# A change to a kernel

A Trainium2 kernel in raw Bass. Each change is traced through the code before it is run; then its result is given, and at the end why.

## The inputs

From the reference program:

~~~python
D_MODEL = 1024
BATCH = 1
SEQ = 256
DEPTH = 2
DEC_BATCH = 8
DEC_SEQ = 1
PAST_LEN = 2048
PAGE_SIZE = 128
D_CONV = D_MODEL
CONV_W = 3
N_HEADS = 4
D_MLSTM = 2 * D_MODEL
DV = D_MLSTM // N_HEADS
DK = DV // 2
D_QK = N_HEADS * DK
CHUNK = 64
D_FF = 2816
EPS = 1e-6
IN_SIZES = (D_CONV, D_CONV, D_CONV, D_QK, D_QK, D_MLSTM, D_MLSTM, N_HEADS, N_HEADS, D_MODEL, D_MODEL)
IN_COLS = 3 * D_CONV + 2 * D_QK + 2 * D_MLSTM + 2 * N_HEADS + 2 * D_MODEL
kernel_name = 'gated_conv_mlstm_macaron_step'
_drawn_inputs = setup_inputs
def setup_inputs(seed: int = 0) -> dict:
    key = jax.random.key(seed)
    ks = jax.random.split(key, 24)
    nrm = lambda k, shp, s: jax.random.normal(k, shp, jnp.float32) * s
    gain = lambda k, shp: 1.0 + 0.05 * jax.random.normal(k, shp, jnp.float32)
    return {
        'x_prompt': nrm(ks[0], (BATCH, SEQ, D_MODEL), 1.0),
        'x_sample': nrm(ks[1], (DEC_BATCH, DEC_SEQ, D_MODEL), 1.0),
        'state_conv': nrm(ks[2], (DEPTH, DEC_BATCH, CONV_W - 1, D_CONV), 1.0),
        'state_mlstm_c': nrm(ks[3], (DEPTH, DEC_BATCH, N_HEADS, DK, DV), 1.0),
        'state_mlstm_n': nrm(ks[4], (DEPTH, DEC_BATCH, N_HEADS, DK), 1.0),
        'state_mlstm_m': nrm(ks[5], (DEPTH, DEC_BATCH, N_HEADS), 1.0),
        'g_ffn1': gain(ks[6], (DEPTH, D_MODEL)),
        'w_ffn1_gu': nrm(ks[7], (DEPTH, D_MODEL, 2 * D_FF), D_MODEL ** -0.5),
        'w_ffn1_down': nrm(ks[8], (DEPTH, D_FF, D_MODEL), D_FF ** -0.5),
        'g_mix': gain(ks[9], (DEPTH, D_MODEL)),
        'w_in': nrm(ks[10], (DEPTH, D_MODEL, IN_COLS), D_MODEL ** -0.5),
        'w_conv': nrm(ks[11], (DEPTH, CONV_W, D_CONV), CONV_W ** -0.5),
        'b_igate': nrm(ks[12], (DEPTH, N_HEADS), 0.1),
        'b_fgate': jnp.linspace(3.0, 6.0, N_HEADS, dtype=jnp.float32) + nrm(ks[13], (DEPTH, N_HEADS), 0.1),
        'g_head': gain(ks[14], (DEPTH, D_MLSTM)),
        'w_proj_a': nrm(ks[15], (DEPTH, D_CONV, D_MODEL), D_CONV ** -0.5),
        'w_proj_b': nrm(ks[16], (DEPTH, D_MLSTM, D_MODEL), D_MLSTM ** -0.5),
        'w_out': nrm(ks[17], (DEPTH, D_MODEL, D_MODEL), D_MODEL ** -0.5),
        'g_ffn2': gain(ks[18], (DEPTH, D_MODEL)),
        'w_ffn2_gu': nrm(ks[19], (DEPTH, D_MODEL, 2 * D_FF), D_MODEL ** -0.5),
        'w_ffn2_down': nrm(ks[20], (DEPTH, D_FF, D_MODEL), D_FF ** -0.5),
        'g_final': gain(ks[21], (D_MODEL,)),
    }
def setup_inputs(seed=0):
    import zlib
    import numpy as np
    out = dict(_drawn_inputs(seed))
    spreads = {}
    factors = {'g_head': 2.923}
    for name, (base, spread) in spreads.items():
        noise = np.random.default_rng([zlib.crc32(name.encode()), seed]).standard_normal(out[name].shape)
        drawn = base * np.exp(spread * noise) if base else spread * noise
        out[name] = __import__('jax').numpy.asarray(drawn.astype(out[name].dtype))
    for name, factor in factors.items():
        out[name] = (out[name] * factor).astype(out[name].dtype)
    return out
~~~

## The kernel

This version passes the check below. Parts that the changes do not touch are left out, as marked.

~~~python
import concourse.bass as bass
from concourse import mybir
from contextlib import ExitStack
F32 = mybir.dt.float32
F32R = mybir.dt.float32r
ACT = mybir.ActivationFunctionType
ALU = mybir.AluOpType
P = 128
DEPTH = 2
D = 1024
NP, NS = 256, 8
T = NP + NS
H, DK, DV = 4, 256, 512
# ... lines 14 to 17 left out
VT_TILES = H * DV // P
VPH = DV // P
KPH = DK // P
# ... lines 21 to 29 left out
FFN_CHUNKS = C_DOWN + DOWN_CHUNKS * DOWN_GROUPS
FFN_GROUPS = 2 * FFN_PAIRS + DOWN_GROUPS
UNIT_GROUPS = D // GW
C_IN = FFN_CHUNKS
# ... lines 34 to 38 left out
G_IN = FFN_GROUPS
# ... lines 40 to 51 left out
ORDER_G = {name: G_IN + UNIT_GROUPS * n for n, name in enumerate(["q", "k", "v0", "v1", "gc", "xa", "gb", "o0", "o1", "ga", "gm"])}
# ... lines 53 to 56 left out
def build_program(nc, x_prompt, x_sample, state_conv, state_c, state_n, state_m, g_ffn1, w_gu1, w_dn1,
                  g_mix, w_in, w_conv, b_i, b_f, g_head, w_pa, w_pb, w_out, g_ffn2, w_gu2, w_dn2, g_final,
                  y_prompt, y_sample, conv_p, c_p, n_p, m_p, conv_s, c_s, n_s, m_s):
    with ExitStack() as ctx:
        def sb(name, shape, dt=F32):
            return ctx.enter_context(nc.sbuf_tensor(name, shape, dt))
        def sem(name):
            return ctx.enter_context(nc.semaphore(name))
# ... lines 65 to 74 left out
        VH = sb("v_heads", [P, VT_TILES, T])
        k_tok = sb("k_tokens", [P, 2, H * DK])
        v_tok = sb("v_tokens", [P, 2, H * DV])
# ... lines 78 to 89 left out
        stage = sb("stage", [P, 2, DV])
        ident = sb("identity", [P, P])
        ones = sb("ones", [P, P])
        causal = sb("causal_limit", [P, NP])
        eps = sb("eps", [P, 1])
# ... lines 95 to 115 left out
        np_col = sb("n_prompt_columns", [P, H * KPH])
        head_den = sb("head_denominators", [P, 2, H])
        head_ms = sb("head_square_columns", [P, 2, H])
# ... lines 119 to 121 left out
        diag = [t[:, :, :].rearrange("p a t -> p (a t)")[:, 0:4 * P].rearrange("p (s t) -> p s t", s=4) for t in (sq_sum, sq)]
        n_out = act_tmp[0:NS * H, 0, 0:DK]
        np_row = act_tmp[0:H * KPH, 1, 0:P]
        h_s = val2[:, 0, 0:P].rearrange("p (h v b) -> p h v b", h=H, v=VPH)
        h_sq = val2[:, 1, 0:P].rearrange("p (h v b) -> p h v b", h=H, v=VPH)
# ... lines 127 to 136 left out
        conv_rows = VH[0:2 * NS, 0:4, :].rearrange("p a t -> p (a t)")[:, 0:D]
        aw = VH[0:H, 12:15, 0:NP]
        rstd_sq = sq_sum[:, 0:1, :]
        rstd_2 = rstd[:, :].rearrange("p (a t) -> p a t", a=1).broadcast_to([P, 2, T])
        aw_t = small[:, SM_AW:SM_S].rearrange("p (kind st h) -> p kind st h", kind=3, st=2)
        s_bc = small[:, SM_S:SM_N].rearrange("p (h kind b) -> p h kind b", h=H, kind=3)
        n_t = small[:, SM_N:SM_CV].rearrange("p (kt b h) -> p kt b h", kt=KPH, b=NS)
        cv_t = small[:, SM_CV:SM_END].rearrange("p (t b j) -> p t b j", t=KT, b=NS)
        x_rows = VH[:, 0:8, :].rearrange("p a t -> p (a t)")[:, 0:2 * D].rearrange("p (s d) -> p s d", s=2)
        xs_rows = VH[0:NS, 8:12, :].rearrange("p a t -> p (a t)")[:, 0:D]
        par_rows = k_tok[:, 0, 0:P]
        gf_rows = k_tok[0:KT, 1, 0:P]
        y_rows = VH[:, 0:12, :].rearrange("p a t -> p (a t)")[:, 0:3 * D].rearrange("p (s d) -> p s d", s=3)
        ps = ctx.enter_context(nc.psum_tensor("psum", [P, 8, 512], F32))
        pair = [ps[:, 0:2, 0:T], ps[:, 2:4, 0:T]]
        V_BANK, S_BANK, T_BANK = 4, 5, 6
        num_s = ps[:, S_BANK, 0:P].rearrange("p (h v b) -> p h v b", h=H, v=VPH)
        den_s = ps[:, S_BANK, P:P + H * NS]
# ... lines 155 to 162 stand in the diff
        chunk_done = sem("chunk_done")
        pair_free = [sem("pair0_free"), sem("pair1_free")]
        const_ready = sem("const_ready")
# ... lines 166 to 202 left out
        av_read = sem("av_read")
        columns_done = sem("columns_done")
        columns_read = sem("columns_read")
        head_root = sem("head_root")
        diag_ready = sem("diag_ready")
        factors_done = sem("factors_done")
        cp_done = sem("c_prompt_done")
        cp_copied = sem("c_prompt_copied")
        np_done = sem("n_prompt_done")
        np_copied = sem("n_prompt_copied")
        npt_done = sem("n_prompt_transposed")
        npt_copied = sem("n_prompt_rows_copied")
        tail_done = sem("tail_transposed")
        tail_copied = sem("tail_copied")
        c_loaded = [sem(f"c_loaded{i}") for i in range(6)]
        c_stored = [sem(f"c_stored{i}") for i in range(6)]
# ... lines 219 to 221 left out
        num_done = sem("sample_num_done")
# ... lines 223 to 231 left out
        stage_stored = [sem("stage_stored0"), sem("stage_stored1")]
# ... lines 233 to 237 left out
        STAGE_STORES = H + 1
        PREP_LOADS = 3 + DEPTH * 5 + 3
        block = ctx.enter_context(nc.Block())
        def own_step(eng):
            eng.sem_inc(passed, 1)
        @block.sync
        def _(sp):
            def load(l, c, slot, dst, src):
                sp.wait_ge(split_lo, l * CHUNKS + c + 1)
                own_step(sp)
                sp.dma_start(dst, src).then_inc(w_loaded[slot], 16)
            def rows_of(w, l, k0, n, col):
                return w[bass.ds(l, 1), k0 * P:(k0 + n) * P, bass.ds(col, GW)].rearrange(
# ... lines 251 to 253 left out
            def ffn(l, base, w_gu, w_dn):
                with sp.Fori(0, FFN_PAIRS) as i:
# ... lines 256 to 264 left out
            def unit(l, c0, col):
                for j in range(8):
                    load(l, c0 + j, j % SLOTS, to(j % SLOTS), rows_of(w_in, l, CK * (j % 2), CK, col + GW * (j // 2)))
# ... lines 268 to 289 left out
        def _(pool):
# ... lines 291 to 298 left out
            pool.memset(eps[:, :], EPS).then_inc(const_ready, 1)
            for s in (chunk_done, *pair_free, *tr_free, *c_stored, *stage_stored, n_stored, m_stored, c_new, b_ready):
                pool.sem_inc(s, 1)
            with pool.Fori(0, DEPTH) as l:
# ... lines 303 to 306 left out
                pool.wait_ge(chunk_done, 1 + l * CHUNKS + C_IN)
                own_step(pool)
                pool.memset(v_rows[:, :].bitcast(F32), 0.0).then_inc(v_zero, 1)
                def load_c(n, s, stores, b, h):
                    pool.wait_ge(num_done, l * (NS * H) + (n + (1 if s < 2 else -1)))
# ... lines 312 to 316 left out
                pool.wait_ge(cp_copied, l * (2 * H) + 2 * H)
# ... lines 318 to 324 left out
        def act_split(act, l, c, slot):
            act.wait_ge(w_loaded[slot], l * (16 * CHUNKS // SLOTS) + (c - slot) * 4 + 16)
            act.activation(hi[slot][:, :], raw[slot][:, :], ACT.Copy).then_inc(split_hi, 1)
# ... lines 328 to 339 left out
        def _(act):
# ... lines 341 to 371 left out
            def norm_root_of(l, n):
                act.wait_ge(norm_sum, l * NORMS + (n + 1))
                act.activation(rstd[:, :], ps[:, 7, 0:T], ACT.Sqrt, bias=eps[:, 0:1], scale=1.0 / D).then_inc(norm_root, 1)
            def ffn(l, which, c0, g0, norm, off):
                def pair_of(i, first):
# ... lines 377 to 384 left out
                    act.activation(G_h[:, bass.ds(i * 2, 2), :], val[:, :, :], ACT.Copy).then_inc(hidden_hi, 1)
# ... lines 386 to 400 left out
            with act.Fori(0, DEPTH) as l:
                def l1(c=0):
                    return l + (1 + c)
                act.wait_ge(chunk_done, 1 + l * CHUNKS)
                act.dma_start(n_old[:, :], state_n[bass.ds(l, 1)].rearrange("a b h k -> (a b h) k")).then_inc(small_loaded, 16)
                act.dma_start(m_old[:, :], state_m[bass.ds(l, 1)].rearrange("a b h -> h (a b)"), allow_slow_non_contiguous=True).then_inc(small_loaded, 16)
                act.wait_ge(prep_tr, 4)
                act.dma_start(conv_rows, state_conv[bass.ds(l, 1)].rearrange("a b j d -> (a b j) d")).then_inc(small_loaded, 16)
                act.dma_start(wg[:, :, :], w_in[bass.ds(l, 1), :, GATE_COL:GATE_COL + 2 * H].rearrange(
                    "a (k p) n -> p (a k) n", p=P)).then_inc(small_loaded, 16)
                act.dma_start(conv_s[bass.ds(l, 1), :, 0, :], state_conv[bass.ds(l, 1), :, 1, :]).then_inc(small_loaded, 16)
# ... lines 412 to 414 left out
                act.wait_ge(wg_zero, l1())
# ... lines 416 to 421 left out
                def unit(c0, evac, sample=lambda g, s: None, last=lambda g: None):
                    for g in range(4):
                        for j in range(2):
                            sample(g, j)
                            ahead(l, c0 + 2 * g + j, 2 * g + j)
                        if evac:
                            evac(g)
                        last(g)
                def gate_part(g):
                    if g == 1:
                        act.wait_ge(gate_exp_in, l1())
                        act.activation(gate_ex, gate_na, ACT.Exp)
                        act.drain()
                        act.activation(gate_ln, gate_ex, ACT.Ln, bias=ones[0:H, 0:1]).then_inc(gate_log, 1)
                    if g == 3:
                        act.wait_ge(gate_rows, l1())
                        act.activation(aw[:, 1, :], aw[:, 0, :], ACT.Exp, bias=rows[:, 0, NP - 1:NP])
                        act.activation(aw[:, 2, :], rows[:, 1, :], ACT.Exp, scale=-1.0)
                        act.activation(s_rows[:, :, :], s_rows[:, :, :], ACT.Exp).then_inc(gate_exps, 1)
                        act.dma_start(m_p[bass.ds(l, 1), 0, :].rearrange("a h -> h a"), rows[:, 1, NP - 1:NP],
                                      allow_slow_non_contiguous=True).then_inc(m_stored, 16)
                        act.dma_start(m_s[bass.ds(l, 1)].rearrange("a b h -> h (a b)"), m_new[:, :],
                                      allow_slow_non_contiguous=True).then_inc(m_stored, 16)
                unit(C_IN, None, lambda g, j: norm_root_of(l, 1) if (g, j) == (0, 1) else None)
                unit(C_IN + 8, None, last=gate_part)
                with act.Fori(0, 2) as i:
                    unit(i * 8 + (C_IN + 16), None)
                def scale_c(n, s, stores, b, h):
                    act.wait_ge(c_loaded[s], l * (16 * PER_SLOT[s]) + (stores * 16 + 16))
                    act.activation(C[s][:, :, :], C[s][:, :, :], ACT.Copy,
                                   scale=s_bc[:, bass.ds(h, 1), 0, b:b + 1].rearrange("p a c -> p (a c)")).then_inc(c_scaled, 1)
                def store_c(n, s, b, h):
                    act.wait_ge(c_new, 1 + l * (NS * H) + (n + 1))
                    act.dma_start(c_s[bass.ds(l, 1), b, bass.ds(h, 1)].rearrange("x y (kt p) v -> p (x y kt) v", p=P),
                                  C[s][:, :, :]).then_inc(c_stored[s], 16)
                def samples(i, n0):
                    h = i + (n0 - 12) // 4
                    def step(g, j):
                        if j == 0:
                            scale_c(i * 4 + (n0 + g), 2 + g, h, g, h)
                    return step, lambda g: store_c(i * 4 + (n0 + g), 2 + g, g, h)
                def token_copy(t):
                    act.wait_ge(tr_done, l * 16 + (t + 1))
                    act.activation(token_dst(t), ps[:, T_BANK + t % 2, :], ACT.Copy).then_inc(tr_free[t % 2], 1)
                def v_row_hi(t):
                    act.wait_ge(v_zero, l1())
                    act.wait_ge(tr_done, l * 16 + (t + 1))
                    act.activation(v_rows[0:NS, (t - 12) * 512:(t - 11) * 512], ps[0:NS, T_BANK + t % 2, :],
                                   ACT.Copy).then_inc(v_hi, 1)
                def head_exps(h):
                    act.wait_ge(decay_arg, l * H + (h + 1))
                    act.activation(decay, decay, ACT.Exp).then_inc(decay_ready, 1)
# ... lines 474 to 486 stand in the diff
                def l1_last(i):
                    for j in range(2):
                        for n in l1_states(i, j):
                            store_c(n, n % 2, 4 + n // H, n % H)
                    if i < 3:
                        for t in range(4 * i, 4 * i + 4):
                            token_copy(t)
# ... lines 494 to 499 stand in the diff
                        head_square((i - 4) // 2)
                unit(C_IN + 32, None, last=l1_last)
                unit(C_IN + 40, None, lambda g, j: l1_state(4 + g, j), lambda g: l1_last(4 + g))
                unit(C_IN + 48, None, lambda g, j: l1_state(8 + g, j), lambda g: l1_last(8 + g))
                act.wait_ge(n_out_ready, l1())
# ... lines 505 to 523 stand in the diff
                act.dma_start(conv_p[bass.ds(l, 1), 0].rearrange("a r d -> (a r) d"),
                              stage[0:2, :, :].rearrange("p a b -> p (a b)")).then_inc(stage_stored[0], 16)
                act.dma_start(conv_s[bass.ds(l, 1), :, 1, :].rearrange("a b d -> (a b) d"),
                              stage[2:2 + NS, :, :].rearrange("p a b -> p (a b)")).then_inc(stage_stored[1], 16)
                act.wait_ge(n_stored, 1 + l * (16 * (H + 1)) + 16 * (H + 1))
                act.sem_inc(n_read, 1)
# ... lines 530 to 536 stand in the diff
                with act.Fori(0, 2) as i:
                    for x in range(2):
                        scale_c(i * 2 + (28 + x), x, i + 6, NS - 1, i * 2 + x)
                        for j in range(2):
                            ahead(l, i * 4 + (C_PA + 2 * x + j), 2 * x + j)
                        store_c(i * 2 + (28 + x), x, NS - 1, i * 2 + x)
                act.wait_ge(hs_sum, l1())
                act.activation(r_den[:, :, :], den_s, ACT.Sqrt, bias=eps[:, 0:1], scale=1.0 / DV).then_inc(hs_root, 1)
                with act.Fori(0, 4) as i:
# ... lines 546 to 561 left out
            for s in range(2):
                act.wait_ge(stage_stored[s], 1 + DEPTH * 16 * STAGE_STORES)
# ... lines 564 to 567 left out
        def _(dve):
# ... lines 569 to 625 left out
            dve.memset(ones[:, :], 1.0).then_inc(split_lo, SLOTS)
            dve.wait_ge(const_ready, 1)
            TT(pick[:, :], ident[:, 0:NS], ident[:, 32:32 + NS], ALU.add).then_inc(prep_copied, 1)
# ... lines 629 to 641 left out
            with dve.Fori(0, DEPTH) as l:
                def l1(c=0):
                    return l + (1 + c)
# ... lines 645 to 647 left out
                dve.wait_ge(wg_hi, l1())
# ... lines 649 to 653 left out
                def unit(c0, evac, sample=lambda g, s: None, last=lambda g: None):
                    for g in range(4):
                        for j in range(2):
                            sample(g, j)
                            ahead(l, c0 + 2 * g + j, 2 * g + j)
                        if evac:
                            wait_group(l, c0 + 2 * g + 2)
                            evac(g)
                        last(g)
# ... lines 663 to 666 left out
                def gate_part(g):
                    if g == 0:
                        dve.wait_ge(gates_done, l1())
# ... lines 670 to 678 left out
                    if g == 1:
                        dve.wait_ge(gate_log, l1())
# ... lines 681 to 705 left out
                dve.wait_ge(small_done, l1())
                dve.tensor_copy(small[:, :], ps[:, T_BANK, 0:SM_END]).then_inc(small_copied, 1)
                dve.drain()
                for p in range(2):
                    dve.wait_ge(pair_free[p], 1 + l * (GROUPS // 2) + (ORDER_G["v0"] // 2))
# ... lines 711 to 722 left out
                with dve.Fori(0, 2) as i:
                    unit(i * 8 + (C_IN + 16), scaled(lambda g: VH[:, bass.ds(i * 8 + 2 * g, 2), :]))
                def sample_state(n, s, b, h):
                    dve.wait_ge(c_scaled, l * (NS * H) + (n + 1))
                    dve.wait_ge(vbc_done, l * (NS * H) + (n + 1))
                    for kt in range(KPH):
                        w = wk_s[:, bass.ds(h, 1), kt, b:b + 1].rearrange("p a c -> p (a c)")
                        ins = STT(C[s][:, kt, :], ps[:, V_BANK, :], w, C[s][:, kt, :], ALU.mult, ALU.add)
                    ins.then_inc(c_new, 1)
                def samples(i, n0):
                    return lambda g, j: sample_state(i * 4 + (n0 + g), 2 + g, g, i + (n0 - 12) // 4) if j == 0 else None
# ... lines 734 to 736 left out
                def v_row_lo(t):
                    dve.wait_ge(v_hi, l * 4 + (t - 11))
                    cols = slice((t - 12) * 512, (t - 11) * 512)
                    TT(v_rows[32:32 + NS, cols], ps[0:NS, T_BANK + t % 2, :], v_rows[0:NS, cols].bitcast(F32),
                       ALU.subtract).then_inc(tr_free[t % 2], 1)
                def head_decay(h):
                    dve.wait_ge(score_done, l * H + (h + 1))
                    STT(decay[:, 0:NP], ps[:, T_BANK + 1, 0:NP], aw_t[:, 0, 0, h:h + 1], causal[:, :], ALU.add, ALU.min)
                    STT(decay[:, NP:NP + P], ps[:, T_BANK + 1, P:NP], aw_t[:, 0, 1, h:h + 1], causal[:, 0:P],
                        ALU.add, ALU.min).then_inc(decay_arg, 1)
                    for st in range(2):
                        kk = k_tok[:, st, h * DK:(h + 1) * DK]
                        TS(kk, kk, aw_t[:, 1, st, h:h + 1], None, ALU.mult)
                    dve.wait_ge(decay_ready, l * H + (h + 1))
                    STT(score, ps[:, T_BANK, 0:NP + P], DK ** -0.5, decay, ALU.mult, ALU.mult).then_inc(score_ready, 1)
                def head_factors():
                    dve.wait_ge(columns_done, l * H + H)
                    TT(head_den[:, :, :], den_c, aw_t[:, 2, :, :], ALU.max)
                    dve.tensor_copy(head_ms[:, :, :], ms_c)
                    dve.drain()
                    STT(head_den[:, :, :], den_c, -1.0, head_den[:, :, :], ALU.mult, ALU.max)
                    dve.drain()
                    dve.reciprocal(head_den[:, :, :], head_den[:, :, :])
                    dve.drain()
# ... lines 761 to 783 stand in the diff
                    TT(r_den[:, :, :], d, s_bc[:, :, 2, :], ALU.max)
                    dve.drain()
                    STT(r_den[:, :, :], d, -1.0, r_den[:, :, :], ALU.mult, ALU.max)
# ... lines 787 to 818 left out
                    TT(U[:, 2 * g:2 * g + 2, :], val[:, :, :], pair[g % 2], ALU.mult).then_inc(pair_free[g % 2], 1)
                def gc_evac(g):
                    TT(U[:, 2 * g:2 * g + 2, :], pair[g % 2], rstd_sq.broadcast_to([P, 2, T]), ALU.mult).then_inc(pair_free[g % 2], 1)
# ... lines 822 to 828 stand in the diff
                dve.tensor_copy(np_row, npt_ps).then_inc(npt_copied, 1)
                dve.wait_ge(tail_done, l1())
# ... lines 831 to 842 stand in the diff
                            w = par[:, bass.ds(l * PARS + (i * 8 + (PAR_HEAD + 2 * g + f)), 1)]
                            STT(val[:, f, 0:NP], act_tmp[:, f, 0:NP], w,
                                VH[:, bass.ds(tile + f, 1), 0:NP].rearrange("p a t -> p (a t)"), ALU.mult, ALU.mult)
                            TS(gate_s[:, bass.ds(tile + f, 1), :].rearrange("p a b -> p (a b)"), act_tmp[:, f, NP:T], w, None, ALU.mult)
                        dve.drain()
                        dve.tensor_copy(B_h[:, bass.ds(tile, 2), 0:NP], val[:, :, 0:NP])
                        dve.drain()
                        TT(B_l[:, bass.ds(tile, 2), 0:NP], val[:, :, 0:NP], B_h[:, bass.ds(tile, 2), 0:NP].bitcast(F32),
                           ALU.subtract).then_inc(b_ready, 1)
                    unit(i * 8 + (C_IN + 56), o_evac, samples(i, 12))
                with dve.Fori(0, 2) as i:
                    unit(i * 8 + (C_IN + 72), scaled(lambda g: QK[:, bass.ds(i * 8 + 2 * g, 2), :]), samples(i, 20))
# ... lines 855 to 861 left out
                def pa_evac(g):
                    dst = GA[:, bass.ds(i * 4 + 2 * g, 2), :]
                    TT(dst, dst, pair[g % 2], ALU.mult).then_inc(pair_free[g % 2], 1)
                dve.wait_ge(sig_done, l * 16 + 16)
                own_step(dve)
                with dve.Fori(0, 2) as i:
# ... lines 868 to 873 left out
                dve.wait_ge(num_done, l * (NS * H) + (NS * H + 2))
                for v in range(VPH):
# ... lines 876 to 879 left out
                for v in range(1, VPH - 1):
                    TT(h_sum[:, :, :], h_sq[:, :, v, :], h_sq[:, :, 0, :] if v == 1 else h_sum[:, :, :], ALU.add)
                    dve.drain()
                TT(h_sum[:, :, :], h_sum[:, :, :], h_sq[:, :, VPH - 1, :], ALU.add).then_inc(hs_sum_ready, 1)
                dve.wait_ge(hs_root, l1())
# ... lines 885 to 922 left out
            for s in range(3):
                n = P if s < 2 else NS
                for half in range(2):
                    dve.wait_ge(y_tr, 2 * s + half + 1)
                    dve.tensor_copy(y_rows[0:n, s, half * 512:(half + 1) * 512], ps[0:n, T_BANK + half, :]).then_inc(y_copied, 1)
        @block.tensor
        def _(pe):
# ... lines 930 to 975 left out
            pe.transpose(ps[:, 4, P:P + KT], gf_rows, ident[0:KT, 0:KT]).then_inc(prep_tr, 1)
# ... lines 977 to 985 left out
            pe.transpose(ps[0:KT, 4, 0:KT], gf_rows[:, 0:KT], ident[0:KT, 0:KT]).then_inc(num_done, 2)
            with pe.Fori(0, DEPTH) as l:
                def l1(c=0):
                    return l + (1 + c)
                ffn(l, 0, 0, 0, OP_NORM1, 0)
                def unit(c0, g0, before=lambda g, s: None, after=lambda g, s: None, end=lambda g: None):
                    for g in range(4):
                        for j in range(2):
                            before(g, j)
                            if j == 0:
                                group_free(l, g0 + g // 2, g % 2)
                            product(l, c0 + 2 * g + j, (2 * g + j) % SLOTS, CK, pair[g % 2], A_h, A_l, CK * j, j == 0, j == 1)
                            after(g, j)
                        end(g)
                unit(C_IN, G_IN // 2, lambda g, j: operand(l, OP_NORM2 + CK * (j + 1)) if g == 0 else None,
                     lambda g, j: norm_sums(l, 1) if (g, j) == (0, 0) else None)
                pe.wait_ge(wg_ready, l1())
# ... lines 1003 to 1009 left out
                unit(C_IN + 8, ORDER_G["k"] // 2)
                pe.wait_ge(gate_exps, l1())
                pe.wait_ge(small_loaded, l * (16 * SMALL_LOADS) + 16 * SMALL_LOADS)
                own_step(pe)
                for kind in range(3):
                    for st in range(2):
                        at = SM_AW + kind * 8 + st * 4
                        pe.transpose(ps[:, T_BANK, at:at + H], aw[:, kind, st * P:(st + 1) * P], ident[0:H, 0:H])
                for h in range(H):
                    at = SM_S + 24 * h
                    pe.matmul(ps[:, T_BANK, at:at + 24], ident[0:H, h:h + 1].broadcast_to([H, P]),
                              s_rows[:, :, :], start=True, stop=True)
                for kt in range(KPH):
                    at = SM_N + 32 * kt
                    pe.transpose(ps[:, T_BANK, at:at + 32], n_old[:, kt * P:(kt + 1) * P], ident[0:NS * H, 0:NS * H])
                for k in range(KT):
                    at = SM_CV + 16 * k
                    ins = pe.transpose(ps[:, T_BANK, at:at + 16], conv_rows[:, k * P:(k + 1) * P], ident[0:2 * NS, 0:2 * NS])
                ins.then_inc(small_done, 1)
                with pe.Fori(0, 2) as i:
                    unit(i * 8 + (C_IN + 16), i * 2 + ORDER_G["v0"] // 2)
                def tokens(t):
                    if t < 2:
                        pe.wait_ge(small_copied, l1())
                    pe.wait_ge(tr_free[t % 2], 1 + l * 8 + t // 2)
                    for x in range(4):
                        if t < 4:
                            src = QK[:, KT + (t // 2) * 4 + x, (t % 2) * P:(t % 2 + 1) * P]
                        elif t < 12:
                            src = VH[:, ((t - 4) // 2) * 4 + x, (t % 2) * P:(t % 2 + 1) * P]
                        else:
                            src = VH[:, (t - 12) * 4 + x, NP:T]
                        rows_n = P if t < 12 else NS
                        ins = pe.transpose(ps[0:rows_n, T_BANK + t % 2, x * P:(x + 1) * P], src, ident[:, :])
                    ins.then_inc(tr_done, 1)
                def scores(h):
                    if h == 0:
# ... lines 1047 to 1053 stand in the diff
                                      QK[:, KT + h * KPH + kt, st * P:(st + 1) * P],
                                      QK[:, h * KPH + kt, st * P:NP], start=kt == 0, stop=kt == KPH - 1)
                    pe.matmul(ps[:, T_BANK + 1, 0:NP], ident[0:H, h:h + 1].broadcast_to([H, P]),
                              rows[:, 0, :], start=True, stop=True).then_inc(score_done, 1)
                def values(h):
                    pe.wait_ge(score_ready, l * H + (h + 1))
                    for v in range(VPH):
                        out = ps[:, T_BANK + v // 2, (v % 2) * NP:(v % 2 + 1) * NP]
                        for st in range(2):
                            w = v_tok[:, st, h * DV + v * P:h * DV + (v + 1) * P]
                            ins = pe.matmul(out[:, st * P:NP], w, score[:, st * NP:st * NP + NP - st * P],
                                            start=st == 0, stop=st == 1)
                    ins.then_inc(av_done, 1)
                    for tt in range(2):
                        for st in range(tt + 1):
                            at = st * NP + (tt - st) * P
                            pe.matmul(den_c[:, tt, h:h + 1], score[:, at:at + P], ones[:, 0:1], start=st == 0, stop=st == tt)
                def head_columns(h):
                    pe.wait_ge(av_read, l * H + (h + 1))
                    for tt in range(2):
                        for v in range(VPH):
                            at = (v % 2) * NP + tt * P
# ... lines 1076 to 1081 stand in the diff
                              v_rows[:, bass.ds(h * DV, DV)], start=True, stop=True).then_inc(vbc_done, 1)
                def numerator(n, s, b, h):
                    pe.wait_ge(c_new, 1 + l * (NS * H) + (n + 1))
                    for v in range(VPH):
                        for kt in range(KPH):
                            out = num_s[:, bass.ds(h, 1), v, b:b + 1].rearrange("p a c -> p (a c)")
                            q = q_s[:, bass.ds(h, 1), kt, b:b + 1].rearrange("p a c -> p (a c)")
                            ins = pe.matmul(out, C[s][:, kt, v * P:(v + 1) * P], q, start=kt == 0, stop=kt == KPH - 1)
                    ins.then_inc(num_done, 1)
                def sample_den():
                    pe.wait_ge(qn_ready, l1())
                    pe.matmul(den_s, ones[:, :], qn_sum[:, :, :], start=True, stop=True)
                    for kt in range(KPH):
                        ins = pe.transpose(n_rows_ps[:, kt * P:(kt + 1) * P], n_new[:, kt, :, :].rearrange("p h b -> p (h b)"), ident[:, :])
                    ins.then_inc(den_done, 1)
                def samples(i, n0):
                    h = i + (n0 - 12) // 4
                    return (lambda g, j: None if j else broadcast_v(i * 4 + (n0 + g), g, h),
                            lambda g, j: numerator(i * 4 + (n0 + g), 2 + g, g, h) if j else None)
                def l1_before(i, j):
                    for n in l1_states(i, j):
                        broadcast_v(n, 4 + n // H, n % H)
# ... lines 1104 to 1109 stand in the diff
                            pe.wait_ge(pair_free[p], 1 + l * (GROUPS // 2) + ORDER_G["gc"] // 2)
                    if i < 4:
                        for t in range(4 * i, 4 * i + 4):
# ... lines 1113 to 1120 stand in the diff
                        scores((i - 3) // 2)
                    if i >= 4 and i % 2 == 0:
                        values((i - 4) // 2)
                unit(C_IN + 32, ORDER_G["gc"] // 2, end=l1_end)
                unit(C_IN + 40, ORDER_G["xa"] // 2, lambda g, j: l1_before(4 + g, j), lambda g, j: l1_after(4 + g, j),
# ... lines 1126 to 1158 stand in the diff
                    for g in range(2):
                        broadcast_v(i * 2 + (28 + g), NS - 1, i * 2 + g)
                        group_free(l, i + G_PA // 2, g)
                        for j in range(2):
# ... lines 1163 to 1165 left out
                pe.wait_ge(hs_sum_ready, l1())
                pe.matmul(den_s, ones[:, :], h_sum[:, :, :], start=True, stop=True).then_inc(hs_sum, 1)
                pe.wait_ge(b_ready, 1 + l * 9 + 9)
                own_step(pe)
                with pe.Fori(0, 2) as i:
# ... lines 1171 to 1174 left out
                with pe.Fori(0, 2) as i:
# ... lines 1176 to 1183 left out
            for s in range(3):
                n = P if s < 2 else NS
                for half in range(2):
                    if s:
                        pe.wait_ge(y_copied, 2 * (s - 1) + half + 1)
                    else:
                        pe.wait_ge(norm_root, DEPTH * NORMS + 1)
                    for k in range(4):
                        ins = pe.transpose(ps[0:n, T_BANK + half, k * P:(k + 1) * P], U[:, 4 * half + k, s * P:s * P + n], ident[:, :])
# ... lines 1193 to 1196 left out
OUTPUTS = [(1, NP, D), (NS, 1, D), (DEPTH, 1, 2, D), (DEPTH, 1, H, DK, DV), (DEPTH, 1, H, DK), (DEPTH, 1, H),
           (DEPTH, NS, 2, D), (DEPTH, NS, H, DK, DV), (DEPTH, NS, H, DK), (DEPTH, NS, H)]
# ... lines 1199 to 1213 left out
~~~

## The check

Each version is built for the chip and then run in the instruction-level simulator with its race detector on. The run must end, and the outputs must be finite and agree with the reference within bounds. A version can fail by a data race, a semaphore race, a deadlock, NaN or inf, wrong values, a read of memory that it has not written, or a refusal by the build. The simulator fills memory that was never written with NaN and refuses most reads of bytes that still belong to an earlier tile. The race detector takes semaphore waits and drains, with what follows from them, as order. Queue order serves between TensorE's matmuls and transposes, except in the row-tile case below; on another engine it does not order a compute instruction's write after an earlier compute instruction's read, whatever the distance. It also counts as data races, when nothing orders them, two engines on one PSUM bank and 32-partition quadrant, reads included; two matmuls from different row tiles of one tiling mode into one bank and quadrant; and two Pool instructions in which different Q7 cores both read or both write the same 16 partitions, the cores being counted from each operand's start partition. A wait on an engine's compute instruction covers its earlier compute instructions. Most reads of SBUF or PSUM bytes last written under another tensor's name are refused, padding included.

## Change 1, to the kernel above

~~~diff
--- before.py
+++ after.py
@@ -155,8 +155,8 @@
         n_rows_ps = ps[0:NS * H, S_BANK, 256:512]
         den_c = ps[:, S_BANK, 160:168].rearrange("p (st h) -> p st h", st=2)
         ms_c = ps[:, S_BANK, 168:176].rearrange("p (st h) -> p st h", st=2)
-        np_ps = ps[:, T_BANK + 1, 0:H * KPH]
-        npt_ps = ps[0:H * KPH, V_BANK, 0:P]
+        np_ps = ps[:, S_BANK, 176:176 + H * KPH]
+        npt_ps = ps[0:H * KPH, S_BANK, 256:256 + P]
         w_loaded = [sem(f"w_loaded{i}") for i in range(SLOTS)]
         split_hi = sem("split_hi")
         split_lo = sem("split_lo")
@@ -474,13 +474,18 @@
                 def head_square(h):
                     act.wait_ge(av_done, l * H + (h + 1))
                     both = ps[:, T_BANK:T_BANK + 2, :].rearrange("p a (b t) -> p (a b) t", b=2)
-                    if h == 0:
-                        for s in range(2):
-                            act.wait_ge(stage_stored[s], 1 + l * (16 * STAGE_STORES))
-                    else:
-                        act.wait_ge(columns_done, l * H + h)
+                    for s in range(2):
+                        act.wait_ge(stage_stored[s], 1 + l * (16 * STAGE_STORES) + 16 * h)
                     act.activation(stage[:, :, :].rearrange("p a (b t) -> p (a b) t", b=2), both, ACT.Square)
                     act.activation(VH[:, VPH * h:VPH * h + VPH, 0:NP], both, ACT.Copy).then_inc(av_read, 1)
+                def prompt_state(h):
+                    for s in range(KPH):
+                        act.wait_ge(cp_done, l * (2 * H) + (2 * h + s + 1))
+                        act.activation(stage[:, s, :], ps[:, T_BANK + s, :], ACT.Copy).then_inc(cp_copied, 1)
+                    for s in range(KPH):
+                        act.wait_ge(cp_copied, l * (2 * H) + (2 * h + s + 1))
+                        act.dma_start(c_p[bass.ds(l, 1), 0, h, s * P:(s + 1) * P, :].rearrange("a p v -> p (a v)"),
+                                      stage[:, s, :]).then_inc(stage_stored[s], 16)
                 def l1_state(i, j):
                     for n in l1_states(i, j):
                         scale_c(n, n % 2, n // 2, 4 + n // H, n % H)
@@ -494,6 +499,8 @@
                     if i == 3:
                         for t in range(12, 16):
                             v_row_hi(t)
+                    if i >= 5 and i % 2 == 1:
+                        prompt_state((i - 5) // 2)
                     if i >= 3 and i % 2 == 1 and i < 11:
                         head_exps((i - 3) // 2)
                     if i >= 4 and i % 2 == 0:
@@ -505,19 +512,8 @@
                 for h in range(H):
                     act.dma_start(n_s[bass.ds(l, 1), :, h, :].rearrange("a b k -> (a b) k"),
                                   n_out[h * NS:(h + 1) * NS, :]).then_inc(n_stored, 16)
-                act.wait_ge(columns_done, l * H + H)
-                for n in range(2 * H):
-                    act.wait_ge(cp_done, l * (2 * H) + (n + 1))
-                    if n == 2:
-                        act.wait_ge(columns_read, l1())
-                        act.activation(head_ms[:, :, :], head_ms[:, :, :], ACT.Sqrt, bias=eps[:, 0:1],
-                                       scale=1.0 / DV).then_inc(head_root, 1)
-                    if n >= 2:
-                        act.wait_ge(stage_stored[n % 2], 1 + l * (16 * STAGE_STORES) + 16 * (n // 2))
-                    act.activation(stage[:, n % 2, :], ps[:, T_BANK + n % 2, :], ACT.Copy).then_inc(cp_copied, 1)
-                    act.wait_ge(cp_copied, l * (2 * H) + (n + 1))
-                    act.dma_start(c_p[bass.ds(l, 1), 0, n // 2, (n % 2) * P:(n % 2 + 1) * P, :].rearrange("a p v -> p (a v)"),
-                                  stage[:, n % 2, :]).then_inc(stage_stored[n % 2], 16)
+                act.wait_ge(columns_read, l1())
+                act.activation(head_ms[:, :, :], head_ms[:, :, :], ACT.Sqrt, bias=eps[:, 0:1], scale=1.0 / DV).then_inc(head_root, 1)
                 act.wait_ge(npt_copied, l1())
                 act.dma_start(n_p[bass.ds(l, 1), 0].rearrange("a h (kt p) -> (a h kt) p", p=P), np_row).then_inc(n_stored, 16)
                 act.wait_ge(tail_copied, l1())
@@ -530,7 +526,7 @@
                 def sigmoids(i, g, name, t):
                     act.wait_ge(pair_free[g % 2], 1 + l * (GROUPS // 2) + (i * 2 + (ORDER_G[name] // 2 + g // 2 + 1)))
                     act.activation(t, t, ACT.Sigmoid).then_inc(sig_done, 1)
-                with act.Fori(0, 2) as i:
+                for i in range(2):
                     unit(i * 8 + (C_IN + 56), lambda g: sigmoids(i, g, "o0", act_tmp[:, :, :]), *samples(i, 12))
                 with act.Fori(0, 2) as i:
                     unit(i * 8 + (C_IN + 72), lambda g: sigmoids(i, g, "ga", QK[:, bass.ds(i * 8 + 2 * g, 2), :]), *samples(i, 20))
@@ -761,23 +757,16 @@
                     TT(head_ms[:, :, :], head_ms[:, :, :], head_den[:, :, :], ALU.mult)
                     dve.drain()
                     TT(head_ms[:, :, :], head_ms[:, :, :], head_den[:, :, :], ALU.mult).then_inc(columns_read, 1)
+                def head_diagonals():
                     dve.wait_ge(head_root, l1())
                     dve.reciprocal(head_f[:, :, :], head_ms[:, :, :])
                     dve.drain()
                     TT(head_f[:, :, :], head_f[:, :, :], head_den[:, :, :], ALU.mult)
+                    dve.drain()
                     for half in range(2):
-                        if half == 0:
-                            dve.drain()
                         for x in range(4):
                             ins = TS(diag[half][:, x, :], ident[:, :], head_f[:, x % 2, 2 * half + x // 2:2 * half + x // 2 + 1], None, ALU.mult)
                         ins.then_inc(diag_ready, 1)
-                def head_scale():
-                    for h in range(H):
-                        dve.wait_ge(factors_done, l * 2 + (h // 2 + 1))
-                        t = VH[:, VPH * h:VPH * (h + 1), 0:NP]
-                        f = ps[:, T_BANK + h // 2:T_BANK + h // 2 + 1, (h % 2) * NP:(h % 2 + 1) * NP]
-                        TT(t, t, f.broadcast_to([P, VPH, NP]), ALU.mult)
-                    dve.drain()
                 def sample_den():
                     dve.wait_ge(den_done, l1())
                     d = den_s.rearrange("p (h b) -> p h b", h=H)
@@ -822,7 +811,8 @@
                 unit(C_IN + 32, gc_evac, last=l1_last)
                 unit(C_IN + 40, xa_evac, lambda g, j: l1_state(4 + g, j), lambda g: l1_last(4 + g))
                 unit(C_IN + 48, gb_evac, lambda g, j: l1_state(8 + g, j), lambda g: l1_last(8 + g))
-                dve.wait_ge(np_done, l1())
+                dve.wait_ge(np_done, l * H + H)
+                dve.wait_ge(num_done, l * (NS * H) + (12 + 2))
                 dve.tensor_copy(np_col[:, :], np_ps).then_inc(np_copied, 1)
                 head_factors()
                 dve.wait_ge(npt_done, l1())
@@ -831,12 +821,15 @@
                 for s in range(2):
                     dve.wait_ge(stage_stored[s], 1 + l * (16 * STAGE_STORES) + 16 * H)
                 dve.tensor_copy(stage[0:2 + NS, :, :], ps[0:2 + NS, T_BANK:T_BANK + 2, :]).then_inc(tail_copied, 1)
-                head_scale()
+                head_diagonals()
                 dve.wait_ge(n_read, l1())
-                own_step(dve)
-                with dve.Fori(0, 2) as i:
+                for i in range(2):
                     def o_evac(g):
                         tile = i * 8 + 2 * g
+                        heads = VH[:, tile:tile + 2, 0:NP]
+                        if tile == 0:
+                            dve.wait_ge(factors_done, l * 2 + 2)
+                        TT(heads, heads, ps[:, T_BANK + i:T_BANK + i + 1, (g // 2) * NP:(g // 2 + 1) * NP].broadcast_to([P, 2, NP]), ALU.mult)
                         TT(act_tmp[:, :, :], pair[g % 2], rstd_2, ALU.mult).then_inc(pair_free[g % 2], 1)
                         dve.wait_ge(sig_done, l * 16 + (i * 4 + (g + 1)))
                         for f in range(2):
@@ -1047,7 +1040,7 @@
                         for p in range(2):
                             pe.wait_ge(tr_free[p], 1 + l * 8 + 8)
                     else:
-                        pe.wait_ge(av_read, l * H + h)
+                        pe.wait_ge(cp_copied, l * (2 * H) + 2 * h)
                     for st in range(2):
                         for kt in range(KPH):
                             pe.matmul(ps[:, T_BANK, st * NP:st * NP + NP - st * P],
@@ -1076,6 +1069,16 @@
                             ins = pe.matmul(ms_c[:, tt, h:h + 1], stage[:, v // 2, at:at + P], ones[:, 0:1],
                                             start=v == 0, stop=v == VPH - 1)
                     ins.then_inc(columns_done, 1)
+                def prompt_state(h):
+                    for n in range(KPH * h, KPH * h + KPH):
+                        for st in range(2):
+                            ins = pe.matmul(np_ps[:, n:n + 1], k_tok[:, st, n * P:(n + 1) * P], ones[:, 0:1], start=st == 0, stop=st == 1)
+                    ins.then_inc(np_done, 1)
+                    for n in range(KPH * h, KPH * h + KPH):
+                        for st in range(2):
+                            ins = pe.matmul(ps[:, T_BANK + n % 2, :], k_tok[:, st, n * P:(n + 1) * P],
+                                            v_tok[:, st, h * DV:(h + 1) * DV], start=st == 0, stop=st == 1)
+                        ins.then_inc(cp_done, 1)
                 def broadcast_v(n, b, h):
                     pe.wait_ge(c_new, 1 + l * (NS * H) + n)
                     pe.matmul(ps[:, V_BANK, :], pick[:, b:b + 1].broadcast_to([P, P]),
@@ -1104,6 +1107,9 @@
                 def l1_after(i, j):
                     for n in l1_states(i, j) if i >= 8 else l1_states(i, 0) if j else ():
                         numerator(n, n % 2, 4 + n // H, n % H)
+                    if i >= 5 and i % 2 == 1 and j == 0:
+                        head_columns((i - 5) // 2)
+                        prompt_state((i - 5) // 2)
                 def l1_end(i):
                     if i == 0:
                         for p in range(2):
@@ -1113,8 +1119,6 @@
                             tokens(t)
                     if i == 3:
                         sample_den()
-                    if i >= 5 and i % 2 == 1:
-                        head_columns((i - 5) // 2)
                     if i >= 3 and i % 2 == 1 and i < 11:
                         if i == 3:
                             pe.wait_ge(n_out_ready, l1())
@@ -1126,33 +1130,22 @@
                      lambda g: l1_end(4 + g))
                 unit(C_IN + 48, ORDER_G["gb"] // 2, lambda g, j: l1_before(8 + g, j), lambda g, j: l1_after(8 + g, j),
                      lambda g: l1_end(8 + g))
-                for n in range(H * KPH):
-                    for st in range(2):
-                        ins = pe.matmul(np_ps[:, n:n + 1], k_tok[:, st, n * P:(n + 1) * P], ones[:, 0:1], start=st == 0, stop=st == 1)
-                ins.then_inc(np_done, 1)
-                for n in range(H * KPH):
-                    h = n // KPH
-                    if n == 1:
-                        pe.wait_ge(np_copied, l1())
-                    if n >= 2:
-                        pe.wait_ge(cp_copied, l * (2 * H) + (n - 1))
-                    for st in range(2):
-                        ins = pe.matmul(ps[:, T_BANK + n % 2, :], k_tok[:, st, n * P:(n + 1) * P],
-                                        v_tok[:, st, h * DV:(h + 1) * DV], start=st == 0, stop=st == 1)
-                    ins.then_inc(cp_done, 1)
+                pe.wait_ge(np_copied, l1())
                 pe.transpose(npt_ps, np_col[:, :], ident[:, :]).then_inc(npt_done, 1)
                 pe.wait_ge(cp_copied, l * (2 * H) + 2 * H)
                 for k in range(KT):
                     ins = pe.transpose(ps[0:2 + NS, T_BANK + k // 4, (k % 4) * P:(k % 4 + 1) * P], u_keep[:, k, :], ident[:, :])
                 ins.then_inc(tail_done, 1)
-                pe.wait_ge(tail_copied, l1())
-                for half in range(2):
-                    pe.wait_ge(diag_ready, l * 2 + (half + 1))
-                    for x in range(4):
-                        ins = pe.matmul(ps[:, T_BANK + half, x * P:(x + 1) * P], ones[:, :], diag[half][:, x, :], start=True, stop=True)
-                    ins.then_inc(factors_done, 1)
-                with pe.Fori(0, 2) as i:
-                    unit(i * 8 + (C_IN + 56), i * 2 + ORDER_G["o0"] // 2, *samples(i, 12))
+                def factors():
+                    pe.wait_ge(tail_copied, l1())
+                    for half in range(2):
+                        pe.wait_ge(diag_ready, l * 2 + (half + 1))
+                        for x in range(4):
+                            ins = pe.matmul(ps[:, T_BANK + half, x * P:(x + 1) * P], ones[:, :], diag[half][:, x, :], start=True, stop=True)
+                        ins.then_inc(factors_done, 1)
+                for i in range(2):
+                    unit(i * 8 + (C_IN + 56), i * 2 + ORDER_G["o0"] // 2, *samples(i, 12),
+                         lambda g: factors() if (i, g) == (0, 0) else None)
                 with pe.Fori(0, 2) as i:
                     unit(i * 8 + (C_IN + 72), i * 2 + ORDER_G["ga"] // 2, *samples(i, 20))
                 with pe.Fori(0, 2) as i:
~~~

### Trace

1. The diff, in order.
 - `np_ps` moves from bank 6+1 to bank 5 (`S_BANK`), columns 176:184. `npt_ps` moves from bank 4 to bank 5, partitions 0:8, columns 256:384.
 - ACT `head_square` now waits on `stage_stored` at 16*h. A new ACT `prompt_state(h)` copies banks 6 and 7 to `stage` and stores them. It is called in `l1_last` for odd i >= 5.
 - The ACT tail loop over `2 * H` is removed. The wait on `columns_read` and the Sqrt remain.
 - ACT `Fori` becomes a Python loop for the `o0` units.
 - DVE splits `head_diagonals` out of `head_factors` and drops `head_scale`. `np_done` is now awaited at `l * H + H`, and a `num_done` wait is added.
 - DVE `o_evac` multiplies by the factors straight from banks 6 and 7. `own_step` and `Fori` go.
 - PE `scores` waits on `cp_copied`. `head_columns` moves into `l1_after` and is followed by the new PE `prompt_state`.
 - The PE tail block shrinks, and `factors` runs at the end of group (0, 0).

2. Map of bank 5: `num_s` 0:128, `den_s` 128:160, `den_c` 160:168, `ms_c` 168:176, `np_ps` 176:184, `n_rows_ps` 256:512 on partitions 0:32, `npt_ps` 256:384 on partitions 0:8. The columns of `np_ps` are free. `npt_ps` reuses the columns of `n_rows_ps`, whose readers run at i=3; before `scores(0)` PE waits for `n_out_ready`. Byte overlap therefore causes no trouble, and bank sharing remains to be tested.

3. Stage buffer, per head. For h=0, `head_square(0)` needs 1 + l*80, reached at l=0 by Pool's seed of 1. ACT then writes `stage` and raises `av_read`. PE `head_columns(0)` reads `stage`, then issues `prompt_state(0)`. ACT overwrites `stage[:, 0, :]` only after `cp_done` 1, an increment on a later PE instruction, and matmuls complete in order. Does `head_square(1)` overwrite a slot still being stored? It waits for 1 + 16 on each slot, one store each. For h=3 the value is 1 + 48. The tail copy on DVE waits for 1 + 64, and the conv stores make 80 per layer, which equals 16 * (H+1). The counts agree.

4. Banks 6 and 7. `values(0)` writes at the end of i=4, and ACT reads in `last(4)`. At i=5, j=0, PE waits for `av_read` 1 and then writes C for head 0. `scores(1)` at the end of i=5 waits for `cp_copied` 2 = 2*1. Could this be a cycle? ACT reaches `prompt_state(0)` in `last(5)` needing only `cp_done` 1 and 2, which precede `scores(1)` on PE. ACT then runs `head_exps(1)`. No cycle appears. At i=11, `prompt_state(3)` gives `cp_done` 8, and the tail transposes wait for `cp_copied` 8.

5. `k_tok` for head h is scaled in `head_decay(h)` before the `score_ready` increment, and `values(h)` waits for that increment. The new matmuls therefore read scaled keys. The order is carried by a wait on a later DVE instruction, which covers earlier ones.

6. `num_done`: the setup transpose adds 2, and numerators 0 to 11 add 12, making 14 at l=0. DVE's wait for 12 + 2 covers every numerator issued before the `o0` units, including those after `prompt_state(3)` at i=11. So the DVE read of `np_ps` is ordered after all earlier PE writes into bank 5.

7. The next DVE and PE instructions sharing bank 5 need the same test. On DVE:
 `dve.tensor_copy(np_col[:, :], np_ps).then_inc(np_copied, 1)`
 followed by `head_factors()`, whose first lines are
 `dve.wait_ge(columns_done, l * H + H)`, `TT(head_den[:, :, :], den_c, aw_t[:, 2, :, :], ALU.max)`, `dve.tensor_copy(head_ms[:, :, :], ms_c)`, and later the STT that again reads `den_c`. All three read bank 5 on partitions 0:128.
 On PE:
 `pe.wait_ge(np_copied, l1())` and `pe.transpose(npt_ps, np_col[:, :], ident[:, :]).then_inc(npt_done, 1)`.
 The transpose writes bank 5, partitions 0:8, quadrant 0.

8. Does anything hold the transpose back until `head_factors` has read? Its only preceding wait is `np_copied` = l + 1, raised by the copy before those reads. `columns_done` was raised by PE itself long before. `columns_read`, raised after the reads, is awaited by ACT only. Does anything make the reads wait for the transpose? DVE waits for `npt_done` only after `head_factors()`. Neither direction is ordered. The columns are disjoint (160:176 against 256:384), but the Trainium skill's PSUM page says collisions go by bank and 32-partition quadrant, whatever the address, and the check counts them as races.

9. Was this closed by the old placement? `npt_ps` was in bank 4, while `den_c` and `ms_c` were in bank 5, so the same instruction order touched two banks. The move removes that separation. At l=0 the values are concrete: `np_copied` becomes 1, then both engines proceed, with three DVE reads on one side and one PE write on the other.

10. Remaining places. `factors()` waits for `tail_copied` before writing banks 6 and 7. DVE `head_diagonals` needs `head_root`, which ACT gives after `columns_read`, with no dependence on the first `o0` group. PE `numerator(12)` waits for `c_new` from a DVE instruction issued after `head_factors`, so it is ordered after those reads. In `o_evac`, tile 0 waits for both factor increments (l*2 + 2), and later tiles read banks 6 and 7 with no PE write between. The multiplication of `heads` and its use in the STT come with the `dve.wait_ge(sig_done, ...)` in between. The `TT` on `act_tmp` carries a `pair_free` increment which ACT awaits before the sigmoid that raises `sig_done`; that covers the earlier `heads` write too.

11. Weighing: counts, cycles and values hold in the printed lines. The unordered pair of step 8 exists on every schedule, in both layers, since no semaphore connects the two sides. No earlier hang or refusal was found. The forecast is a PSUM bank conflict on bank 5, quadrant 0, between PE's `npt_ps` transpose and DVE's reads of `den_c` and `ms_c`, reported as a data race.

Verdict before the run: it fails with a data race (chance of passing: 4 in 100).

### Result

The version failed with a data race.

~~~text
PsumBankConflict: PSUM bank conflict (core 0): PE WRITE(psum) and the earlier DVE READ(psum) both use PSUM bank 5, partitions 0-31, and nothing orders them: the earlier instruction is DVE instruction #363 and engine PE is only synchronized with DVE instructions through #361.
Prior Instruction I-4823 : DVE TensorCopy out=[dt.float32@head_square_columns_set:[[8, 128], [1, 8]]] in=[dt.float32@psum_set+2728:[[4096, 128], [1, 8]]] 
Current Instruction I-8594 :  PE Matmult wait:S[n_prompt_copied]>=R[PE_tmp_6968] out=[dt.float32@psum_set+2816:[[4096, 8], [1, 128]]] in=[dt.float32@identity_set:[[128, 128], [1, 128]], dt.float32@n_prompt_columns_set:[[8, 128], [1, 8]]] start_tensor_calc=True stop_tensor_calc=True is_transpose=True tile_size=(128, 32) tile_position=(0, 0)  update:S[n_prompt_transposed]++1
~~~

## Trying a fix

Step 8 found it: PE's transpose into `npt_ps` (psum+2816) is synchronized only through DVE #361, while #363 reads `ms_c` (psum+2728) in bank 5. PE must also wait for `columns_read`, raised after all these reads; this keeps the new placement.

~~~diff
--- before.py
+++ after.py
@@ -1132,4 +1132,5 @@
                      lambda g: l1_end(8 + g))
                 pe.wait_ge(np_copied, l1())
+                pe.wait_ge(columns_read, l1())
                 pe.transpose(npt_ps, np_col[:, :], ident[:, :]).then_inc(npt_done, 1)
                 pe.wait_ge(cp_copied, l * (2 * H) + 2 * H)
~~~

`columns_read` rises once per layer, on a DVE instruction after every read of `den_c` and `ms_c`, so its wait at `l1()` orders the transpose after them. A cycle is the new risk, but `head_factors` needs only `columns_done`, already raised by PE, and DVE waits for `npt_done` afterwards. The later numerators wait for `c_new`, after the `npt_ps` copy. A second fault in left-out lines or in the unrolled `o0` units could still show; that weighs less. Chance of passing: 85 in 100.

The patched version passed the check.

The pass confirms that the wait for `columns_read` orders the transpose after DVE's reads of `den_c` and `ms_c`, with no deadlock or second fault; the patched version was not run on a chip. It cures the fault. It also holds the tail transposes, which write banks 6 and 7 and were no part of the fault, until `columns_read`. An alternative is to issue the tail transposes first and put the `columns_read` wait after them. The `np_copied` wait would then stay in front of the tail transposes unless the left-out writes of `u_keep` prove to be ordered otherwise. With the patch as it stands, the `np_copied` wait is redundant.

## Why change 1 failed

The rule that decides the case, one bank and quadrant whatever the columns, comes from the check and from the Trainium skill's PSUM page. The passing kernel had two protections: `npt_ps` lay in bank 4, and from n = 4 on PE's waits for `cp_copied` followed ACT's third copy, which came after `columns_read`. The change removed both. The page gives `PSUM_COLLISION` and possibly wrong data when a TensorE write and a VectorE read overlap, so a chip would be harmed then.

The trace in hindsight. The forecast was right, and step 8 decided it.

Step 9 is false in part: "the same instruction order touched two banks". The old order differed. PE's wait at n = 4 for `cp_copied` 3 already placed the later transpose after ACT's third copy, which followed `columns_read`. The old transpose thus came after the reads even apart from the bank, and the bank separation was only one of the two protections lost.

Step 6's count of numerators 0 to 11 rests on the left-out `l1_states`, though the printed `samples(i, 12)` of the `o0` units, which starts at number 12, agrees with it.

The patched version leaves the paths of steps 3, 4, 5 and 10 unchanged, apart from the later start of the two sets of transposes, and they ran clean in the simulator.

To carry over. When a PSUM view moves into a bank that other engines read or write, check by bank and quadrant that each access to the view is ordered, one way or the other, against each of theirs. Where the same change removes code that carried waits, list the orders that those waits gave.
